# A change to a kernel

A Trainium2 kernel in raw Bass. Each change is traced through the code before it is run; then its result is given, and at the end why.

## The inputs

From the reference program:

~~~python
D_MODEL = 1024
BATCH = 1
SEQ = 256
DEPTH = 2
SC_GROUPS = 8
SC_WIDTH = 512
SC_WIDTH_CONV = 3
CF_GROUPS = 8
CF_WIDTH = 512
CF_WIDTH_CONV = 31
EV_IN = 3 * SC_WIDTH + 2 * CF_WIDTH
EV_OUT_IN = SC_WIDTH + CF_WIDTH
LRU_HEADS = 8
LRU_WIDTH = 512
LRU_BLOCK = LRU_WIDTH // LRU_HEADS
LRU_CONV = 4
LRU_C = 8.0
DIL_PATTERNS = ((128, 1), (512, 4), (2048, 16))
N_DIL_GROUPS = len(DIL_PATTERNS)
DIL_HEADS = 4
DIL_HEAD_DIM = 64
DIL_OUT = DIL_HEADS * DIL_HEAD_DIM
DIL_QKV = N_DIL_GROUPS * DIL_OUT
ATTN_BLOCK = 128
OD_IN = 2 * LRU_WIDTH + 3 * DIL_QKV
OD_OUT_IN = LRU_WIDTH + DIL_OUT
D_FF = 2816
FFN_CONV = 3
N_EVEN = (DEPTH + 1) // 2
N_ODD = DEPTH // 2
EPS = 1e-6
N_HEADS = 8
HEAD_DIM = 128
N_KV_HEADS = 2
Q_PER_KV = N_HEADS // N_KV_HEADS
ATTN_WIDTH = N_HEADS * HEAD_DIM
KV_WIDTH = N_KV_HEADS * HEAD_DIM
IDX_HEADS = 8
IDX_DIM = 64
TOPK_MAX = 256
Q_BLOCK = 128
ROPE_THETA = 500000.0
ROPE_FRACTION = 4
SSD_EXPAND = 2
SSD_INNER = SSD_EXPAND * D_MODEL
SSD_GROUPS = 4
def setup_inputs(seed=0):
    out = dict(first_inputs(seed))
    for name, value in second_inputs(seed + 1).items():
        if name != "x":
            out[name + "_2"] = value
    return out
def setup_inputs(seed=0):
    import zlib
    import numpy as np
    out = dict(_drawn_inputs(seed))
    spreads = {}
    factors = {'ev_cf_conv_b': 2.984,
     'ev_cf_ln_b': 5.711,
     'od_lru_ba': 8.0,
     'od_lru_bx': 8.0,
     'od_q_norm_g': 7.817,
     'od_k_norm_g': 8.0,
     'ffn_conv_b': 5.003,
     'norm_mix_w_2': 2.769,
     'ssd_conv_b_2': 7.348,
     'ssd_norm_w_2': 5.156,
     'norm_ffn_w_2': 3.585,
     'ffn_conv_b_2': 7.187,
     'norm_final_w_2': 8.061,
     'ssd_d_2': 4.177}
    for name, (base, spread) in spreads.items():
        noise = np.random.default_rng([zlib.crc32(name.encode()), seed]).standard_normal(out[name].shape)
        drawn = base * np.exp(spread * noise) if base else spread * noise
        out[name] = __import__('jax').numpy.asarray(drawn.astype(out[name].dtype))
    for name, factor in factors.items():
        out[name] = (out[name] * factor).astype(out[name].dtype)
    return out
~~~

## The kernel

This version passes the check below. Parts that the changes do not touch are left out, as marked.

~~~python
from contextlib import ExitStack
import numpy as np
import concourse.bass as bass
from concourse import mybir
F32 = mybir.dt.float32
F32R = mybir.dt.float32r
ALU = mybir.AluOpType
ACT = mybir.ActivationFunctionType
AX_X = mybir.AxisListType.X
P = 128
T = 256
D = 1024
# ... lines 13 to 15 left out
ROUND_AHEAD, SPLIT_AHEAD = 3, 2
# ... lines 17 to 32 left out
HID = 14
# ... lines 34 to 39 left out
XI = 2048
XCH = XI // P
SH, SG, SN = 32, 4, 128
# ... lines 43 to 46 left out
IN_SPLITS = (NH * HD, NKV * HD, NKV * HD, IH * ID, ID, IH, XI, XBC, SH, D, D)
# ... lines 48 to 54 left out
def starts(stages, at):
    where = {}
    for name, n in stages:
        where[name] = at
# ... lines 59 to 64 left out
COUNT = dict(FIRST + SECOND)
# ... lines 66 to 71 left out
def columns(parts):
    where, at = {}, 0
    for name, n in parts:
        where[name] = at
# ... lines 76 to 86 left out
CCOL, NCONST = columns([
# ... lines 88 to 94 left out
class Slab:
# ... lines 96 to 101 left out
    def ahead(self, by):
        return Slab(self.sems, self.number + by) if self.number + by < SLABS else None
# ... lines 104 to 122 left out
class Chain:
    def __init__(self, eng, sem, base=0):
        self.eng, self.sem, self.base, self.n = eng, sem, base, 0
    def link(self, ins):
        self.n += 1
        ins.then_inc(self.sem, 1)
        self.eng.wait_ge(self.sem, self.base + self.n)
SOFTPLUS_LINKS = 14
LAM_LINKS = SOFTPLUS_LINKS + 2
DT_LINKS = SOFTPLUS_LINKS + 2
IX_LINKS = 2 * (IH + 1 + 2 * (TOPK // 8) + 2)
def build(nc, dram):
    ctx = ExitStack()
    with ctx:
        def sb(name, shape, dtype=F32):
            return ctx.enter_context(nc.sbuf_tensor(name, shape, dtype))
# ... lines 139 to 225 left out
        s.dt_e = sem("dt_e")
        s.dt_chain = sem("dt_chain")
        s.dt_tr = sem("dt_tr")
        s.dt_tok = sem("dt_tok")
# ... lines 230 to 247 left out
        s.xt_tr = sem("xt_tr")
        s.xt_copied = sem("xt_copied")
        s.a_exp = sem("a_exp")
        s.cum_hi = sem("cum_hi")
        s.cum_lo = sem("cum_lo")
        s.ident_r = sem("ident_r")
# ... lines 254 to 257 left out
        s.ssd_exp = sem("ssd_exp")
        s.ssd_m = sem("ssd_m")
# ... lines 260 to 285 left out
        def hid_at(c, n=1):
            near = c < KC
            part = slice(c, c + n) if near else slice(c - KC, c - KC + n)
            return [(hid_hi, hid_lo) if near else (hid_hi_far, hid_lo_far)][0], part
        def hid_parts(c, n=1):
            (hi, lo), part = hid_at(c, n)
            return hi[:, part, :], lo[:, part, :]
        par = sb("par", [P, NPARAM, 1])
        cst = sb("cst", [P, NCONST])
        std = sb("std", [P, 2, 2 * T])
        eps = sb("eps", [P, 1])
# ... lines 297 to 305 stand in the diff
        sqf = sq[:, :, :].rearrange("p c t -> p (c t)")
        lin = [psum(f"lin{i}", [P, 2, T]) for i in range(RING)]
        stat = psum("stat", [P, 2 * T])
        logit = psum("logit", [P, 4, T])
        tr = psum("tr", [P, 2 * T])
        def cut(at, chunks):
            return arena[:, at * T:(at + chunks) * T].rearrange("p (c t) -> p c t", t=T)
# ... lines 313 to 329 left out
        q2, k2, v2, qi2, ki2 = cut(0, 8), cut(8, 2), cut(10, 2), cut(12, 4), cut(16, 1)
# ... lines 331 to 333 left out
        xtok = [[arena[:, at * T:(at + 2) * T] for at in tile_at] for tile_at in ((12, 14, 8, 10), (57, 59, 61, 63))]
        gates = arena[:, 17 * T:33 * T].rearrange("p (m g t) -> p m g t", g=2, t=T)
# ... lines 336 to 338 left out
        dtb = cut(71, 3)
        m_buf = arena[:, 0:6 * T].rearrange("p (b c) -> p b c", b=4)
        cbm = arena[:, 6 * T:6 * T + T + P]
# ... lines 342 to 346 left out
        seg_e = sqf[:, 3 * T:6 * T].rearrange("p (b c) -> p b c", b=2)
        y_raw = sq[:, 6:8, :]
        ident = cst[:, CCOL["ident"]:CCOL["ident"] + P]
# ... lines 350 to 355 left out
        def slab_at(stage, n, l=None):
            return Slab(s, AT[stage] + n if l is None else AT2[stage] + l * PER_LAYER + n)
# ... lines 358 to 361 left out
        XT_ORDER = ((1, 0), (0, 0), (1, 1), (0, 1), (1, 2), (1, 3), (0, 2), (0, 3))
        def split_lo(eng, slab, half):
            if slab is None:
                return
            slab.wait_hi(eng, half)
            part = slice(0, slab.width)
            eng.tensor_tensor(w_lo[slab.slot][:, half, part], w_raw[slab.slot][:, half, part],
                              w_hi[slab.slot][:, half, part].bitcast(F32), ALU.subtract).then_inc(s.w_lo[half], 1)
        def take_over(eng, stage, half, l=None):
            eng.wait_ge(s.w_lo[half], slab_at(stage, 0, l).number + SPLIT_AHEAD)
        def lo_part(eng, lo, whole, hi):
            return eng.tensor_tensor(lo, whole, hi.bitcast(F32), ALU.subtract)
        MERGED = (8, 9, 10, 11, 12, 13, 0, 1)
# ... lines 375 to 382 left out
        def _(sp):
            def stream(stage, l=None):
                def body(slab, n, j):
                    at = n if l is None else l * COUNT[stage] + n
# ... lines 387 to 405 left out
        def _(pool):
            def norm_lo(n, chunks, whole):
                for c in chunks:
                    pool.wait_ge(s.h_hi, DC * n + c + 1)
                    pool.wait_ge(s.h_f32, DC * n + c + 1)
                    lo_part(pool, h_lo[:, c, :], whole[:, c, :], h_hi[:, c, :]).then_inc(s.h_lo_p, 1)
            def add_squares(n, j):
# ... lines 413 to 415 left out
                pool.tensor_tensor(sq[:, 0:2, :], sq[:, 0:2, :], sq[:, 2 * j:2 * j + 2, :], ALU.add).then_inc(s.norm_pre, 1)
# ... lines 417 to 431 left out
            def weights(stage, l=None, both=False):
                def body(slab, n, j):
                    split_lo(pool, slab.ahead(SPLIT_AHEAD), 0)
                    if both:
                        split_lo(pool, slab.ahead(SPLIT_AHEAD), 1)
                if both:
                    take_over(pool, stage, 1, l)
                slabs(stage, body, l)
            def ffn(f, n, l=None):
                sfx, base = stage_ffn(f, l)
                def up(off):
                    def body(slab, n, j):
                        hi, lo = hid_parts(n)
                        pool.wait_ge(s.hid_hi, base + off + n + 1)
                        lo_part(pool, lo, prod[:, j % 2:j % 2 + 1, :], hi).then_inc(s.hid_split, 1)
                    return body
                slabs("upA" + sfx, up(0), l)
                slabs("upB" + sfx, up(UP_A), l)
# ... lines 450 to 455 stand in the diff
                nc.gpsimd.memset(prod[:, b, :], 0.0).then_inc(s.hid_split, 1)
            add_squares(0, 1)
            add_squares(0, 2)
            for n in range(SPLIT_AHEAD):
                split_lo(pool, Slab(s, n), 0)
            norm_lo(0, range(DC // 2), sq)
            for stage in ("ev_cf", "ev_sc", "ev_b"):
                weights(stage, both=True)
            residual("ev_out", 1)
            ffn(0, 2)
            weights("od_lru")
            weights("od_qk", both=True)
            weights("od_v", both=True)
            residual("od_out", 3)
            ffn(1, 4)
            for l in range(2):
                weights("kidtwi", l, both=True)
# ... lines 473 to 480 stand in the diff
                    t, kv = u // 2, u % 2
                    out = (slice(None), slice(kv * QPK, (kv + 1) * QPK), slice(t * P, t * P + P))
# ... lines 483 to 486 left out
                    lo_part(pool, hid_lo[out], raw, hid_hi[out]).then_inc(s.a_lo, 1)
# ... lines 488 to 490 left out
                def gates_weights(slab, n, j):
                    if n >= 1:
# ... lines 493 to 500 stand in the diff
                    at = 4 * (g % 2)
                    pool.tensor_tensor(sq[:, at:at + 2, :], sq[:, at:at + 2, :], sq[:, at + 2:at + 4, :], ALU.add)\
# ... lines 503 to 505 left out
                for g in range(SG):
                    split_lo(pool, slab_at("pa", g, l).ahead(SPLIT_AHEAD), 0)
                    if g + 2 < SG:
                        bn_add(g + 2)
                weights("ps", l)
# ... lines 511 to 513 left out
        def _(pe):
# ... lines 515 to 693 left out
            def at_logits(u):
                head, t = u // 2, u % 2
                lo = 64 * (head % 2)
# ... lines 697 to 712 left out
            for u in range(2 * DIL_H):
                head, t = u // 2, u % 2
                lo = 64 * (head % 2)
# ... lines 716 to 728 left out
                for b in range(nb):
                    where = tr[:, b * P:b * P + P] if b < 4 else stat[:, T + (b - 4) * P:T + (b - 3) * P]
                    g, st = b // (t + 1), b % (t + 1)
                    at = g * (t + 1) * P + st * P
# ... lines 733 to 746 left out
            def layer(l):
                rope_unit = [0]
                def swap(which, n, stage, at=0):
                    r = rope_unit[0]
                    rope_unit[0] += 1
                    slab_at(stage, at, l).wait_released(pe)
# ... lines 753 to 758 left out
                def index_products(b):
# ... lines 760 to 762 left out
                    for i in range(4):
                        head = 4 * half + i
                        lo = 64 * (head % 2)
# ... lines 766 to 788 left out
                def da_logits(u):
                    t, kv = u // 2, u % 2
                    n = (t + 1) * P
                    for i in range(QPK):
                        mm = nc.tensor.matmul(logit[:, i, 0:n], q2[:, kv * QPK + i, t * P:t * P + P],
                                              k2[:, kv, 0:n], start=True, stop=True)
                    mm.then_inc(s.da_logits, 1)
                def dt_by_token():
                    pe.wait_ge(s.dt_chain, DT_LINKS * (l + 1))
                    pe.wait_ge(s.wi_copied, l + 1)
                    for i, row in enumerate((0, 2)):
                        for t in range(2):
                            mm = nc.tensor.transpose(tr[:, (2 * i + t) * SH:(2 * i + t + 1) * SH],
                                                     dtb[0:SH, row, t * P:t * P + P], ident[0:SH, 0:SH])
# ... lines 803 to 810 stand in the diff
                slabs("xbc", xbc_slab, l)
                def by_token(b):
                    t, quarter = XT_ORDER[b]
                    if b == 0:
                        pe.wait_ge(s.xbc_silu, 12 * (l + 1))
                    else:
                        pe.wait_ge(s.xt_copied, 8 * l + b)
                    for i in range(4):
                        mm = nc.tensor.transpose(stat[:, i * P:i * P + P], xbc[:, 4 * quarter + i, t * P:t * P + P], ident)
                    mm.then_inc(s.xt_tr, 1)
                for u in range(4):
# ... lines 822 to 826 left out
                    if u == 0:
                        pe.wait_ge(s.dt_tok, l + 1)
                    else:
                        pe.wait_ge(s.da_out, 4 * l + u)
                    if t == 1:
                        pe.wait_ge(s.xt_copied, 8 * l + 2 * u)
# ... lines 833 to 839 left out
                    for st in range(t + 1):
                        mm = nc.tensor.matmul(tr[:, :], v2[:, st, kv * P:kv * P + P], pt[:, st, 0:4 * P],
                                              start=(st == 0), stop=(st == t))
                    mm.then_inc(s.da_pv, 1)
                    by_token(2 * u)
                    slab_products(slab_at("z", 2 * u + 1, l), h_op)
                    by_token(2 * u + 1)
                def running_sums(c):
# ... lines 848 to 857 stand in the diff
                running_sums(0)
                pe.wait_ge(s.da_out, 4 * l + 4)
                for c in range(XCH):
                    where = (tr, stat)[c % 2]
# ... lines 862 to 864 left out
                    if c % 4 == 0:
                        g = c // 4
                        bank_read()
                        nc.tensor.matmul(where[:, 0:T], xbc[:, XCH + g, 0:P], xbc[:, XCH + SG + g, :],
                                         start=True, stop=True)
                        nc.tensor.matmul(where[:, T:T + P], xbc[:, XCH + g, P:T], xbc[:, XCH + SG + g, P:T],
# ... lines 871 to 873 left out
                    if c % 2 == 0:
                        slab_products(slab_at("gates", c // 2, l), h_op)
# ... lines 876 to 888 stand in the diff
                    slab_products(slab_at("pa", g, l), hid_op())
                    pe.wait_ge(s.bn_pre, SG * l + g + 1)
                    for k in range(2):
                        mm = nc.tensor.matmul((tr, stat)[g % 2][:, 0:T], const("mean512"),
# ... lines 893 to 905 left out
        def _(act):
# ... lines 907 to 922 left out
            def norm_root(n):
                act.wait_ge(s.norm_sum, n + 1)
                nc.scalar.activation(std[:, 0, 0:T], stat[:, 0:T], ACT.Sqrt, bias=eps[:, :]).then_inc(s.norm_std, 1)
            def norm(n):
                for c in range(DC):
                    act.wait_ge(s.h_f32, DC * n + c + 1)
                    nc.scalar.activation(h_hi[:, c, :], sq[:, c, :], ACT.Copy).then_inc(s.h_hi, 1)
# ... lines 930 to 954 left out
            def ffn(f, n, l=None):
                sfx, base = stage_ffn(f, l)
                def hid_round(c):
                    act.wait_ge(s.ffn_prod, base + c + 1)
                    hi, lo = hid_parts(c % HID)
                    nc.scalar.activation(hi, prod[:, c % HID % 2:c % HID % 2 + 1, :], ACT.Copy).then_inc(s.hid_hi, 1)
# ... lines 961 to 1019 left out
            def sc_copy(slab, n, j):
                done(slab)
                nc.scalar.activation(sc_c[:, n, :], lin[slab.bank][:, 0, :], ACT.Copy)
                nc.scalar.activation(sc_x[:, n, :], lin[slab.bank][:, 1, :], ACT.Copy).then_inc(s.bank_free[slab.bank], 1)
# ... lines 1024 to 1036 left out
            nc.scalar.activation(hid_hi[:, 0:NC4, :], sc_acc[:, :, :], ACT.Copy).then_inc(s.y_sc_hi, 1)
# ... lines 1038 to 1042 left out
            nc.scalar.activation(std[:, 0, 0:T], tr[:, 0:T], ACT.Sqrt, bias=eps[:, :]).then_inc(s.ln_std, 1)
# ... lines 1044 to 1051 left out
            nc.scalar.activation(small[:, 8:12], small[:, 4:8], ACT.Exp, scale=-1.0).then_inc(s.lam_e, 1)
# ... lines 1053 to 1066 left out
            def qk_root(n):
# ... lines 1068 to 1070 left out
                nc.scalar.activation(std[:, n % 2, :], stat[:, :], ACT.Sqrt, bias=eps[:, :]).then_inc(s.qk_std, 1)
# ... lines 1072 to 1099 left out
            def at_exp(u):
                n = DIL_G * (u % 2 + 1) * P
                act.wait_ge(s.at_max, u + 1)
                nc.scalar.activation(score[:, u % 2, 0:n], score[:, u % 2, 0:n], ACT.Exp,
                                     bias=small[:, 16 + u:17 + u], accum_out=small[:, 24 + u:25 + u]).then_inc(s.at_exp, 1)
            at_exp(0)
            act.wait_ge(s.lru_y, 1)
            nc.scalar.activation(hid_hi[:, 0:NC4, :], lru_hs[:, :, :], ACT.Copy).then_inc(s.lru_y_hi, 1)
            v_copy(2)
            at_exp(1)
            for u in range(2 * DIL_H):
                head, t = u // 2, u % 2
                lo = 64 * (head % 2)
# ... lines 1113 to 1115 left out
                ins = nc.scalar.activation(pt1[u % 2][:, 0:first], tr[:, 0:first], ACT.Copy)
                if n > first:
                    ins = nc.scalar.activation(pt1[u % 2][:, first:n], stat[:, T:T + n - first], ACT.Copy)
                ins.then_inc(s.at_pt, 1)
                act.wait_ge(s.at_pv, u + 1)
                nc.scalar.activation(acc[lo:lo + 64, 0, head // 2, t * P:t * P + P], at_bank[u % 2][lo:lo + 64, 0, 0:P],
                                     ACT.Copy).then_inc(s.at_out, 1)
                if u + 2 < 2 * DIL_H:
                    at_exp(u + 2)
            act.wait_ge(s.at_out, 2 * DIL_H)
            nc.scalar.activation(hid_hi[:, NC4:NC4 + 2, :], acc[:, 0, :, :], ACT.Copy).then_inc(s.att_hi, 1)
# ... lines 1127 to 1133 stand in the diff
                    r = rope_unit[0]
                    rope_unit[0] += 1
                    if r >= 2:
                        act.wait_ge(s.rope_done, 8 * l + r - 1)
                    return nc.scalar.activation(rope_raw[:, r % 2, 0:chunks, :], lin[slab.bank][:, 0:chunks, :], ACT.Copy)
# ... lines 1139 to 1141 left out
                nc.scalar.activation(dscr[0:SH + IH, 2, :], lin[slab.bank][0:SH + IH, 1, :], ACT.Identity,
                                     bias=pcol2(l, "dt_bias")[0:SH + IH, :]).then_inc(s.bank_free[slab.bank], 1)
                nc.scalar.activation(small[0:SH, 40:41], pcol2(l, "a_log")[0:SH, :], ACT.Exp).then_inc(s.a_exp, 1)
                act.wait_ge(s.dt_abs, l + 1)
                nc.scalar.activation(dscr[0:SH, 3, :], dscr[0:SH, 3, :], ACT.Exp, scale=-1.0).then_inc(s.dt_e, 1)
# ... lines 1147 to 1149 left out
                def rectified(b):
                    n = (b // 2 + 1) * P
                    act.wait_ge(s.ix_mm, 4 * l + b + 1)
                    nc.scalar.activation(ix_rel[:, b, :, 0:n], logit[:, :, 0:n], ACT.Relu).then_inc(s.ix_rel, 1)
                rope_copy(slab_at("qi", 0, l))
                act.wait_ge(s.wi_tr, l + 1)
                nc.scalar.activation(small[:, 42:58], tr[:, 0:2 * IH], ACT.Copy).then_inc(s.wi_copied, 1)
# ... lines 1157 to 1159 left out
                    rope_copy(slab_at("q", n, l))
                    rectified(n)
# ... lines 1162 to 1171 stand in the diff
                    for i in range(QPK):
                        ins = nc.scalar.activation(da_score[u % 2][:, i, 0:n], da_score[u % 2][:, i, 0:n], ACT.Exp,
                                                   bias=small[:, 16 + i:17 + i], accum_out=small[:, 24 + i:25 + i])
                    ins.then_inc(s.da_exp, 1)
                def xbc_silu(n):
                    slab_at("xbc", n, l).wait_released(act)
# ... lines 1178 to 1183 stand in the diff
                        ins = nc.scalar.activation(acc[:, j % 2, i, :], lin[slab.bank][:, i, :], ACT.Identity,
                                                   bias=pcol2(l, "ssd_b", 2 * n + i),
# ... lines 1186 to 1191 left out
                slabs("xbc", xbc_conv, l)
                xbc_silu(COUNT["xbc"] - 1)
# ... lines 1194 to 1203 stand in the diff
                    for st in range(t + 1):
                        nc.scalar.activation(pt[:, st, 0:4 * P], (tr, stat)[st][:, :], ACT.Copy).then_inc(s.da_pt, 1)
# ... lines 1206 to 1209 left out
                    z_silu(slab, 2 * u)
                    act.wait_ge(s.da_pv, 4 * l + u + 1)
# ... lines 1212 to 1222 stand in the diff
                    slab = slab_at("gates", n, l)
                    nc.scalar.activation(gates[:, n, :, :], lin[slab.bank][:, :, :], ACT.Sigmoid)\
                        .then_inc(s.bank_free[slab.bank], 1)
                for m in range(XCH // 2):
                    for head in range(4 * m, 4 * m + 4):
                        i = head % 2
                        act.wait_ge(s.ssd_seg, SH * l + head + 1)
                        nc.scalar.activation(seg_e[:, i, :], seg[:, i, :], ACT.Exp).then_inc(s.ssd_exp, 1)
                    done(slab_at("gates", m, l))
# ... lines 1232 to 1237 left out
                def bn_round(g):
                    act.wait_ge(s.bn_chain, 2 * (SG * l + g) + 2)
                    part = h_hi[:, 4 * g:4 * g + 4, :] if g < 2 else hid_hi[:, 4 * g - 8:4 * g - 4, :]
                    nc.scalar.activation(part, zs[:, 4 * g:4 * g + 4, :], ACT.Copy).then_inc(s.bn_hi, 1)
# ... lines 1242 to 1258 left out
                def merge_round(slab, n, j):
                    if n < 6:
                        done(slab)
                    if n >= 4:
                        slab.wait_released(act)
                        at = MERGED[2 * j]
# ... lines 1265 to 1274 left out
        def _(dve):
            tt, stt, ts = nc.vector.tensor_tensor, nc.vector.scalar_tensor_tensor, nc.vector.tensor_scalar
            def norm(n, gain, stage=None, l=None):
                norm_root(n)
                for c in range(DC):
                    stt(sq[:, c, :], x[:, c, :], gain(c), std[:, 0, 0:T], ALU.mult, ALU.mult).then_inc(s.h_f32, 1)
                norm_lo(n, range(DC // 2, DC), sq)
                if stage is not None:
                    weights(slab_at(stage, COUNT[stage] - 1, l))
# ... lines 1284 to 1298 stand in the diff
            def norm_lo(n, chunks, whole):
                for c in chunks:
                    dve.wait_ge(s.h_hi, DC * n + c + 1)
                    dve.wait_ge(s.h_f32, DC * n + c + 1)
                    lo_part(nc.vector, h_lo[:, c, :], whole[:, c, :], h_hi[:, c, :]).then_inc(s.h_lo_v, 1)
# ... lines 1304 to 1343 left out
            def ffn(f, l=None):
                sfx, base = stage_ffn(f, l)
                def up(off):
                    def body(slab, n, j):
# ... lines 1348 to 1370 left out
                        tt(prod[:, b, :], sil[:, b, :], value, ALU.mult).then_inc(s.ffn_prod, 1)
# ... lines 1372 to 1382 left out
            chain = Chain(dve, s.lam_chain)
# ... lines 1384 to 1438 left out
            lo_part(nc.vector, hid_lo[:, 0:NC4, :], sc_acc[:, :, :], hid_hi[:, 0:NC4, :]).then_inc(s.y_sc_lo, 1)
# ... lines 1440 to 1443 left out
            for i in range(2):
                part = slice(2 * i, 2 * i + 2)
                tt(diff[:, part, :], diff[:, part, :], std[:, 0, 0:T].unsqueeze(1).to_broadcast([P, 2, T]), ALU.mult)\
                    .then_inc(s.ln_scaled, 1)
            for c in range(NC4):
                dve.wait_ge(s.u_ready, c + 1)
                lo_part(nc.vector, hid_lo[:, NC4 + c, :], sq[:, c, :], hid_hi[:, NC4 + c, :]).then_inc(s.u_lo, 1)
            take_over(dve, "ev_out", 1)
            add_residual("ev_out", None, 1)
            ffn(0)
            norm(2, lambda c: pcol("mix_g1", c), "dnB0")
            dve.wait_ge(s.loaded_later, 64)
# ... lines 1456 to 1462 stand in the diff
                weights(slab)
                dve.wait_ge(s.lru_t0, n + 1)
# ... lines 1465 to 1476 left out
            for n in range(COUNT["od_qk"]):
                qk_norm(n)
                if n == 3:
# ... lines 1480 to 1484 left out
                    stt(lru_m[:, :, :], lru_m[:, :, :], 1.0, lru_th[:, :, :], ALU.add, ALU.mult).then_inc(s.lru_m2, 1)
# ... lines 1486 to 1505 left out
            tt(lru_hs[:, :, :], lru_hs[:, :, :], lru_gate[:, :, :], ALU.mult).then_inc(s.lru_y, 1)
            for u in range(2 * DIL_H):
# ... lines 1508 to 1516 left out
                if u == 0:
                    dve.wait_ge(s.lru_y_hi, 1)
                    lo_part(nc.vector, hid_lo[:, 0:NC4, :], lru_hs[:, :, :], hid_hi[:, 0:NC4, :]).then_inc(s.lru_y_lo, 1)
            dve.wait_ge(s.att_hi, 1)
            lo_part(nc.vector, hid_lo[:, NC4:NC4 + 2, :], acc[:, 0, :, :], hid_hi[:, NC4:NC4 + 2, :]).then_inc(s.att_lo, 1)
# ... lines 1522 to 1524 left out
            def layer(l):
# ... lines 1526 to 1530 left out
                def rope(out, chunks, which):
                    r = rope_unit[0]
                    rope_unit[0] += 1
                    base = 8 * 2 * l + 2 * r
                    raw, part = rope_raw[:, r % 2, 0:chunks, :], rope_t[:, 0, 0:chunks, :]
                    cos, sin = (const(f"{f}_{which}", T).unsqueeze(1).to_broadcast([P, chunks, T])
                                for f in ("cos", "sin"))
                    dve.wait_ge(s.rope_rot, 8 * l + r + 1)
                    tt(out, raw, cos, ALU.mult).then_inc(s.rope_chain, 1)
                    tt(part, stat[:, 0:chunks * T].rearrange("p (c t) -> p c t", t=T), sin, ALU.mult)\
# ... lines 1541 to 1558 stand in the diff
                    n = (t + 1) * P
                    row = ix_sc[:, 0, 0:n]
                    b = 2 * t + half
                    dve.wait_ge(s.ix_rel, 4 * l + b + 1)
                    for i in range(4):
                        head, rel = 4 * half + i, ix_rel[:, b, 2 * (i % 2) + i // 2, 0:n]
                        w = small[:, 42 + t * IH + head:43 + t * IH + head]
                        if head == 0:
                            ix.link(ts(row, rel, w, None, ALU.mult))
# ... lines 1568 to 1586 left out
                rope(k2[:, :, :], 2, "attn")
                weights(slab_at("q", 0, l))
                rounds = TOPK // 8
                for n in range(4):
                    rope(q2[:, 2 * n:2 * n + 2, :], 2, "attn")
                    weights(slab_at("q", n + 1, l) if n < 3 else slab_at("v", 0, l))
                    if n < 2:
                        index_scores(0, n)
                    elif n == 2:
                        top_eights(0, range(0, rounds // 2))
# ... lines 1597 to 1602 stand in the diff
                    dve.wait_ge(s.da_logits, 4 * l + u + 1)
                    if u >= 2:
                        dve.wait_ge(s.da_tr, 4 * l + u - 1)
                    sc4 = da_score[u % 2][:, :, 0:n]
                    for i in range(QPK):
                        ins = stt(sc4[:, i, :], logit[:, i, 0:n], HD ** -0.5, sel[:, t, 0:n], ALU.mult, ALU.add)
                    ins.then_inc(s.da_masked, 1)
                    dve.wait_ge(s.da_masked, 4 * l + u + 1)
                    nc.vector.tensor_reduce(small[:, 16:20], sc4, AX_X, ALU.max, negate=True).then_inc(s.da_max, 1)
                dc = Chain(dve, s.da_chain, 4 * l)
                def da_probs(u):
                    sc4 = da_score[u % 2][:, :, 0:(u // 2 + 1) * P]
                    dve.wait_ge(s.da_exp, 4 * l + u + 1)
                    dc.link(nc.vector.reciprocal(small[:, 32:36], small[:, 24:28]))
                    for i in range(QPK):
                        ins = ts(sc4[:, i, :], sc4[:, i, :], small[:, 32 + i:33 + i], None, ALU.mult)
                    ins.then_inc(s.da_p, 1)
# ... lines 1620 to 1625 stand in the diff
                               5 * (12 * l + n), s.bank_free[slab.bank])
                    if n < 2:
                        index_scores(1, n)
                    elif n < 2 + rounds:
                        top_eights(1, range(n - 2, n - 1))
                    elif n == 2 + rounds:
# ... lines 1632 to 1634 left out
                    if n == 7:
                        da_probs(0)
# ... lines 1637 to 1649 stand in the diff
                    dve.wait_ge(s.ssd_abc, XCH * l + c + 1)
                    for t, (lo, n) in enumerate(((0, T), (T, P))):
# ... lines 1652 to 1664 stand in the diff
                    dve.wait_ge(s.ssd_y, XCH * l + c + 1)
                    stt(y_raw[:, j % 2, :], xbc[:, c, :], pcol2(l, "ssd_d", c), (tr, stat)[j % 2][:, 0:T],
                        ALU.mult, ALU.add).then_inc(s.ssd_raw, 1)
                def ssd_group(g, first):
                    dve.wait_ge(s.ssd_cb, SG * l + g + 1)
                    tt(cbm[:, 0:T], tr[:, 0:T], const("tril", T + P)[:, 0:T], ALU.mult)
                    tt(cbm[:, T:T + P], tr[:, T:T + P], const("tril", T + P)[:, T:], ALU.mult).then_inc(s.ssd_cbm, 1)
                    dve.wait_ge(s.ssd_cbm, SG * l + g + 1)
                    for j in range(4):
# ... lines 1674 to 1683 stand in the diff
                ssd_out(XCH - 1, 3)
# ... lines 1685 to 1691 stand in the diff
                    tt(merged[:, 2 * n:2 * n + 2, :], lin[slab.bank][:, :, :], gates[:, 2 * n:2 * n + 2, 0, :], ALU.mult)\
                        .then_inc(s.bank_free[slab.bank], 1)
                def bn_rest(g):
                    dve.wait_ge(s.bn_hi, SG * l + g + 1)
                    part = (slice(None), slice(4 * (g % 2), 4 * (g % 2) + 4), slice(None))
                    lo, hi = (h_lo, h_hi) if g < 2 else (hid_lo, hid_hi)
                    lo_part(nc.vector, lo[part], zs[:, 4 * g:4 * g + 4, :], hi[part]).then_inc(s.bn_lo, 1)
                for g in range(SG):
                    pa(slab_at("pa", g, l), g)
# ... lines 1701 to 1711 left out
                def merged_rest(j):
                    dve.wait_ge(s.merged_hi, 4 * l + j + 1)
                    hi, lo = hid_parts(MERGED[2 * j], 2)
# ... lines 1715 to 1744 left out
def constants():
# ... lines 1746 to 1767 left out
    for t in range(2):
        rows, n = slice(t * P, (t + 1) * P), (t + 1) * P
# ... lines 1770 to 1772 left out
    after = (k >= q).astype(np.float32)
# ... lines 1774 to 1781 left out
def tile(n, at=0):
    return np.arange(at + n * P, at + n * P + P)
def pair(a, b, at=0, at_b=None):
    return np.concatenate([tile(a, at), tile(b, at if at_b is None else at_b)])
def pairs(n, at=0):
# ... lines 1787 to 1799 left out
def kernel(**inputs):
# ... lines 1801 to 1819 left out
    at = np.cumsum((0,) + IN_SPLITS)
# ... lines 1821 to 1858 left out
    for n, w in enumerate((i["od_lru_wa"][0], i["od_lru_wx"][0])):
        for head in range(8):
            lo = 64 * (head % 2)
# ... lines 1862 to 1870 left out
~~~

## The check

Each version is built for the chip and then run in the instruction-level simulator with its race detector on. The run must end, and the outputs must be finite and agree with the reference within bounds. A version can fail by a data race, a semaphore race, a deadlock, NaN or inf, wrong values, a read of memory that it has not written, or a refusal by the build. The simulator fills memory that was never written with NaN and refuses most reads of bytes that still belong to an earlier tile.

## Change 1, to the kernel above

~~~diff
--- before.py
+++ after.py
@@ -297,9 +297,8 @@
         acc = sb("acc", [P, 2, 2, T])
         sil = std[:, :, T:2 * T]
         score = arena[:, 57 * T:65 * T].rearrange("p (b n) -> p b n", b=2)
-        cum_hi = sb("cum_hi", [SH, T], F32R)
-        cum_lo = sb("cum_lo", [SH, T], F32R)
-        ident_r = sb("ident_r", [SH, SH], F32R)
+        cum_parts = sb("cum_parts", [P, T], F32R)
+        ident_r = sb("ident_r", [P, SH], F32R)
         dt_tok_sb = sb("dt_tok_sb", [P, 4 * SH])
         dt_tok = dt_tok_sb[:, :].rearrange("p (i t h) -> p i t h", i=2, t=2)
         small = sb("small", [P, 64])
@@ -450,6 +449,8 @@
                 take_over(pool, "dnB" + sfx, 0, l)
                 residual("dnB" + sfx, n, l)
             nc.gpsimd.memset(eps[:, :], EPS)
+            nc.gpsimd.memset(cum_parts[2 * SH:P, :], 0.0)
+            nc.gpsimd.memset(ident_r[2 * SH:P, :], 0.0)
             nc.gpsimd.memset(u_pad[:, :, 0:CF_TAPS - 1], 0.0)
             nc.gpsimd.memset(t_pad[:, :, 0:SC_TAPS - 1], 0.0).then_inc(s.pads, 1)
             for b in range(2):
@@ -473,8 +474,6 @@
                 weights("qi", l, both=True)
                 for stage in ("k", "q", "v", "xbc"):
                     weights(stage, l)
-                pool.wait_ge(s.cum_hi, l + 1)
-                lo_part(pool, cum_lo[:, :], dtb[0:SH, 2, :], cum_hi[:, :]).then_inc(s.cum_lo, 1)
                 for u in range(4):
                     split_lo(pool, slab_at("z", 2 * u, l).ahead(SPLIT_AHEAD), 0)
                     split_lo(pool, slab_at("z", 2 * u + 1, l).ahead(SPLIT_AHEAD), 0)
@@ -493,8 +492,6 @@
                         ssd_gate(2 * n - 1, 1)
                     ssd_gate(2 * n, 0)
                     split_lo(pool, slab.ahead(SPLIT_AHEAD), 0)
-                    split_lo(pool, slab.ahead(SPLIT_AHEAD), 1)
-                take_over(pool, "gates", 1, l)
                 slabs("gates", gates_weights, l)
                 def bn_add(g):
                     pool.wait_ge(s.bn_sq, SG * l + g + 1)
@@ -803,8 +800,9 @@
                     mm.then_inc(s.dt_tr, 1)
                 def xbc_slab(slab, n, j):
                     slab_products(slab, h_op)
+                    if n == 2:
+                        dt_by_token()
                     if n == 0:
-                        dt_by_token()
                         pe.wait_ge(s.rope_done, 8 * l + 8)
                         pe.wait_ge(s.ix_rel, 4 * l + 4)
                         da_logits(0)
@@ -848,10 +846,8 @@
                     if c >= 2:
                         pe.wait_ge(s.ssd_seg, SH * l + 2 * c - 2)
                     for i in range(2):
-                        head = ident_r[:, 2 * c + i:2 * c + i + 1].to_broadcast([SH, P])
-                        out = logit[:, 2 * (c % 2) + i, :]
-                        nc.tensor.matmul(out, head, cum_hi[:, :], start=True, stop=False)
-                        mm = nc.tensor.matmul(out, head, cum_lo[:, :], start=False, stop=True)
+                        head = ident_r[:, 2 * c + i:2 * c + i + 1].to_broadcast([P, P])
+                        mm = nc.tensor.matmul(logit[:, 2 * (c % 2) + i, :], head, cum_parts[:, :], start=True, stop=True)
                     mm.then_inc(s.ssd_abc, 1)
                 pe.wait_ge(s.ident_r, 1)
                 pe.wait_ge(s.cum_lo, l + 1)
@@ -876,13 +872,13 @@
                     if c == 0:
                         pe.wait_ge(s.xt_copied, 8 * l + 8)
                     bank_read()
-                    for head in (2 * c, 2 * c + 1):
-                        lo = 64 * (head % 2)
-                        pe.wait_ge(s.ssd_m, SH * l + head + 1)
-                        by_tok = [xtok[t][head // 8][:, head % 8 * 64:head % 8 * 64 + 64] for t in range(2)]
-                        nc.tensor.matmul(where[lo:lo + 64, 0:T], by_tok[0], m_buf[:, head % 4, 0:T], start=True, stop=False)
-                        mm = nc.tensor.matmul(where[lo:lo + 64, P:T], by_tok[1], m_buf[:, head % 4, T:T + P],
-                                              start=False, stop=True)
+                    pe.wait_ge(s.ssd_m, SH * l + 2 * c + 2)
+                    for t, (to, of) in enumerate(((slice(0, T), slice(0, T)), (slice(P, T), slice(T, T + P)))):
+                        for head in (2 * c, 2 * c + 1):
+                            lo = 64 * (head % 2)
+                            by_tok = xtok[t][head // 8][:, head % 8 * 64:head % 8 * 64 + 64]
+                            mm = nc.tensor.matmul(where[lo:lo + 64, to], by_tok, m_buf[:, head % 4, of],
+                                                  start=(t == 0), stop=(t == 1))
                     mm.then_inc(s.ssd_y, 1)
                 pe.wait_ge(s.a_lo, 4 * (l + 1))
                 for g in range(SG):
@@ -1127,7 +1123,10 @@
             residual("od_out", 3, lambda c: pcol("ffn_g1", c))
             ffn(1, 4)
             act.wait_ge(s.loaded_later, 64)
-            nc.scalar.activation(ident_r[:, :], ident[0:SH, 0:SH], ACT.Copy).then_inc(s.ident_r, 1)
+            for i in range(2):
+                rows = slice(i * SH, (i + 1) * SH)
+                ins = nc.scalar.activation(ident_r[rows, :], ident[rows, rows], ACT.Copy)
+            ins.then_inc(s.ident_r, 1)
             def layer(l):
                 rope_unit = [0]
                 def raw_copy(slab, chunks):
@@ -1162,10 +1161,6 @@
                 slab = slab_at("v", 0, l)
                 done(slab)
                 nc.scalar.activation(v2[:, :, :], lin[slab.bank][:, :, :], ACT.Copy).then_inc(s.bank_free[slab.bank], 1)
-                act.wait_ge(s.dt_tr, l + 1)
-                nc.scalar.activation(dt_tok_sb[:, :], tr[:, 0:4 * SH], ACT.Copy).then_inc(s.dt_tok, 1)
-                act.wait_ge(s.dt_chain, DT_LINKS * (l + 1))
-                nc.scalar.activation(cum_hi[:, :], dtb[0:SH, 2, :], ACT.Copy).then_inc(s.cum_hi, 1)
                 def da_exp(u):
                     n = (u // 2 + 1) * P
                     act.wait_ge(s.da_max, 4 * l + u + 1)
@@ -1178,6 +1173,12 @@
                     nc.scalar.activation(xbc[:, 2 * n:2 * n + 2, :], acc[:, n % 2, :, :], ACT.Silu).then_inc(s.xbc_silu, 1)
                 def xbc_conv(slab, n, j):
                     done(slab)
+                    if n == 0:
+                        act.wait_ge(s.dt_chain, DT_LINKS * (l + 1))
+                        nc.scalar.activation(cum_parts[0:SH, :], dtb[0:SH, 2, :], ACT.Copy).then_inc(s.cum_hi, 1)
+                    if n == 3:
+                        act.wait_ge(s.dt_tr, l + 1)
+                        nc.scalar.activation(dt_tok_sb[:, :], tr[:, 0:4 * SH], ACT.Copy).then_inc(s.dt_tok, 1)
                     if n >= 2:
                         act.wait_ge(s.xbc_silu, 12 * l + n - 1)
                     for i in range(2):
@@ -1194,10 +1195,6 @@
                 def z_silu(slab, n):
                     nc.scalar.activation(zs[:, 2 * n:2 * n + 2, :], lin[slab.bank][:, :, :], ACT.Silu)\
                         .then_inc(s.bank_free[slab.bank], 1)
-                def by_token(b):
-                    t, quarter = XT_ORDER[b]
-                    act.wait_ge(s.xt_tr, 8 * l + b + 1)
-                    nc.scalar.activation(xtok[t][quarter], stat[:, :], ACT.Copy).then_inc(s.xt_copied, 1)
                 for u in range(4):
                     t = u // 2
                     act.wait_ge(s.da_tr, 4 * l + u + 1)
@@ -1212,11 +1209,9 @@
                     if u >= 2:
                         act.wait_ge(s.a_lo, 4 * l + u - 1)
                     nc.scalar.activation(acc[:, u % 2, :, :], tr[:, :], ACT.Copy).then_inc(s.da_out, 1)
-                    by_token(2 * u)
                     slab = slab_at("z", 2 * u + 1, l)
                     slab.wait_done(act)
                     z_silu(slab, 2 * u + 1)
-                    by_token(2 * u + 1)
                     weights_hi(slab.ahead(ROUND_AHEAD))
                 def gate_sig(n):
                     act.wait_ge(s.ssd_raw, XCH * l + 2 * n + 2)
@@ -1284,15 +1279,23 @@
             def weights(slab, halves=(1,)):
                 for half in halves:
                     split_lo(dve, slab.ahead(SPLIT_AHEAD), half)
-            def softplus(chain, out, arg, mag, e, scratch):
+            def softplus(chain, out, arg, e, scratch):
+                softplus_ratio(chain, e, scratch)
+                softplus_series(chain, scratch, (13, 11, 9, 7, 5, 3))
+                softplus_sum(chain, out, arg, e, scratch)
+            def softplus_ratio(chain, e, scratch):
                 a, b = scratch
                 chain.link(ts(a, e, 2.0, None, ALU.add))
                 chain.link(nc.vector.reciprocal(b, a))
                 chain.link(tt(e, e, b, ALU.mult))
                 chain.link(tt(a, e, e, ALU.mult))
                 chain.link(ts(b, a, 1.0 / 15.0, None, ALU.mult))
-                for odd in (13, 11, 9, 7, 5, 3):
+            def softplus_series(chain, scratch, odds):
+                a, b = scratch
+                for odd in odds:
                     chain.link(stt(b, b, 1.0 / odd, a, ALU.add, ALU.mult))
+            def softplus_sum(chain, out, arg, e, scratch):
+                a, b = scratch
                 chain.link(stt(b, b, 1.0, e, ALU.add, ALU.mult))
                 chain.link(ts(a, arg, 0.0, None, ALU.max))
                 chain.link(stt(out, b, 2.0, a, ALU.mult, ALU.add))
@@ -1456,7 +1459,7 @@
             chain.link(stt(small[:, 4:8], lam, -1.0, lam, ALU.mult, ALU.max))
             ts(small[:, 12:16], lam, -1.0, None, ALU.mult)
             dve.wait_ge(s.lam_e, 1)
-            softplus(chain, small[:, 4:8], small[:, 12:16], None, small[:, 8:12], (small[:, 58:62], small[:, 32:36]))
+            softplus(chain, small[:, 4:8], small[:, 12:16], small[:, 8:12], (small[:, 58:62], small[:, 32:36]))
             chain.link(ts(small[:, 0:4], small[:, 4:8], -8.0, None, ALU.mult))
             assert chain.n == LAM_LINKS
             def lru_conv(slab, n, j):
@@ -1541,18 +1544,24 @@
                         .then_inc(s.rope_chain, 1)
                     dve.wait_ge(s.rope_chain, base + 2)
                     tt(out, out, part, ALU.add).then_inc(s.rope_done, 1)
-                rope(ki2[:, :, :], 1, "idx")
                 dt, adt, cum = (dtb[0:SH, i, :] for i in range(3))
                 arg, mag = dscr[0:SH, 2, :], dscr[0:SH, 3, :]
                 slab_at("kidtwi", 0, l).wait_released(dve)
                 stt(mag, arg, -1.0, arg, ALU.mult, ALU.max).then_inc(s.dt_abs, 1)
-                dve.wait_ge(s.dt_e, l + 1)
+                rope(ki2[:, :, :], 1, "idx")
                 ch = Chain(dve, s.dt_chain, DT_LINKS * l)
-                softplus(ch, dt, arg, None, mag, (adt, cum))
-                dve.wait_ge(s.a_exp, l + 1)
-                ch.link(ts(adt, dt, small[0:SH, 40:41], -1.0, ALU.mult, ALU.mult))
-                ch.link(nc.vector.tensor_tensor_scan(cum, adt, adt, 0.0, ALU.add, ALU.min))
-                assert ch.n == DT_LINKS
+                def step_sizes(n):
+                    if n == 0:
+                        dve.wait_ge(s.dt_e, l + 1)
+                        softplus_ratio(ch, mag, (adt, cum))
+                    elif n < 3:
+                        softplus_series(ch, (adt, cum), ((13, 11, 9), (7, 5, 3))[n - 1])
+                    else:
+                        softplus_sum(ch, dt, arg, mag, (adt, cum))
+                        dve.wait_ge(s.a_exp, l + 1)
+                        ch.link(ts(adt, dt, small[0:SH, 40:41], -1.0, ALU.mult, ALU.mult))
+                        ch.link(nc.vector.tensor_tensor_scan(cum, adt, adt, 0.0, ALU.add, ALU.min))
+                        assert ch.n == DT_LINKS
                 ix = Chain(dve, s.ix_chain, IX_LINKS * l)
                 dve.wait_ge(s.wi_copied, l + 1)
                 def index_scores(t, half):
@@ -1597,6 +1606,7 @@
                     else:
                         top_eights(0, range(rounds // 2, rounds))
                         selection(0)
+                    step_sizes(n)
                 def da_mask(u):
                     t = u // 2
                     n = (t + 1) * P
@@ -1620,6 +1630,9 @@
                 def xbc_taps(slab, n, j):
                     b = j % 2
                     weights(slab)
+                    if n == 1:
+                        dve.wait_ge(s.cum_hi, l + 1)
+                        lo_part(nc.vector, cum_parts[SH:2 * SH, :], cum, cum_parts[0:SH, :]).then_inc(s.cum_lo, 1)
                     dve.wait_ge(s.xbc_t0, 12 * l + n + 1)
                     older_taps([acc[:, b, i, :] for i in range(2)], [lin[slab.bank][:, i, :] for i in range(2)],
                                SSD_TAPS, lambda k, i: pcol2(l, "ssd_w", k * XBC_CH + 2 * n + i), s.xbc_tap,
@@ -1637,13 +1650,23 @@
                 assert COUNT["xbc"] > 2 + rounds
                 slabs("xbc", xbc_taps, l)
                 assert ix.n == IX_LINKS
+                def stepped(b):
+                    t, quarter = XT_ORDER[b]
+                    dve.wait_ge(s.xt_tr, 8 * l + b + 1)
+                    by_head = (P, 8, XI // SH)
+                    out, of = (a.rearrange("p (h n) -> p h n", h=8) for a in (xtok[t][quarter], stat[:, :]))
+                    tt(out, of, dt_tok[:, 0, t, 8 * quarter:8 * quarter + 8].unsqueeze(2).to_broadcast(by_head), ALU.mult)\
+                        .then_inc(s.xt_copied, 1)
+                dve.wait_ge(s.dt_tok, l + 1)
                 for u in range(4):
                     if u < 3:
                         da_mask(u + 1)
                     weights(slab_at("z", 2 * u, l))
                     if u < 3:
                         da_probs(u + 1)
+                    stepped(2 * u)
                     weights(slab_at("z", 2 * u + 1, l))
+                    stepped(2 * u + 1)
                 dve.wait_ge(s.dt_tok, l + 1)
                 def ssd_seg(c, j, i):
                     head = 2 * c + i
@@ -1652,13 +1675,11 @@
                         ins = ts(seg[:, i, lo:lo + n], logit[:, 2 * (j % 2) + i, T - n:T], dt_tok[:, 1, t, head:head + 1],
                                  0.0, ALU.subtract, ALU.min)
                     ins.then_inc(s.ssd_seg, 1)
-                def ssd_m(c, j, i):
-                    head = 2 * c + i
-                    dve.wait_ge(s.ssd_exp, SH * l + head + 1)
-                    for t, (lo, n) in enumerate(((0, T), (T, P))):
-                        ins = stt(m_buf[:, 2 * (j % 2) + i, lo:lo + n], seg_e[:, i, lo:lo + n],
-                                  dt_tok[:, 0, t, head:head + 1], cbm[:, lo:lo + n], ALU.mult, ALU.mult)
-                    ins.then_inc(s.ssd_m, 1)
+                def ssd_m(c, j):
+                    dve.wait_ge(s.ssd_exp, SH * l + 2 * c + 2)
+                    at = 2 * (j % 2)
+                    tt(m_buf[:, at:at + 2, :], seg_e[:, :, :], cbm.unsqueeze(1).to_broadcast([P, 2, T + P]), ALU.mult)\
+                        .then_inc(s.ssd_m, 2)
                 def ssd_out(c, j):
                     if c >= 2:
                         dve.wait_ge(s.ssd_ydone, XCH * l + c - 1)
@@ -1674,10 +1695,11 @@
                         c = 4 * g + j
                         ssd_seg(c, j, 0)
                         ssd_seg(c, j, 1)
-                        ssd_m(c, j, 0)
-                        ssd_m(c, j, 1)
+                        ssd_m(c, j)
                         if j >= 1 or not first:
                             ssd_out(c - 1, j + 3)
+                        if j % 2:
+                            weights(slab_at("gates", c // 2, l))
                 ssd_group(0, True)
                 for g in range(1, SG):
                     ssd_group(g, False)
@@ -1685,7 +1707,6 @@
                 dve.wait_ge(s.ssd_raw, XCH * (l + 1))
                 dve.wait_ge(s.ssd_ydone, XCH * (l + 1) - 1)
                 tt(zs[:, XCH - 1, :], y_raw[:, 1, :], zs[:, XCH - 1, :], ALU.mult).then_inc(s.ssd_ydone, 1)
-                take_over(dve, "pa", 1, l)
                 def pa(slab, n):
                     weights(slab)
                     slab.wait_done(dve)
~~~

### Trace

**1. The diff in order.**
- Allocation: `cum_hi`, `cum_lo` become one `cum_parts` [128, T] F32R; `ident_r` becomes [128, 32].
- Pool setup: zeros in partitions 64 to 127 of both.
- Pool: the cum low part goes; half 1 of the gates split goes, with its `take_over`.
- PE: `dt_by_token` moves behind xbc slab 2; the running sum is one K=128 matmul; the y matmuls are reordered under one `ssd_m` wait.
- ACT: `ident_r` is copied in two row blocks; `cum_hi` moves to xbc n=0, `dt_tok` to n=3; the xtok copies go.
- DVE: softplus is split in three and spread over q n=0..3; cum low at xbc n=1; `stepped` writes xtok times dt; `ssd_m` takes two heads and increments by 2; gates half 1 is split here; `take_over(dve, "pa", 1, l)` goes.

**2. cum_parts, who writes each row?** Rows 0:32 come from the ACT copy (`cum_hi`), rows 32:64 from `lo_part(nc.vector, cum_parts[SH:2 * SH, :], cum, ...)`, rows 64:128 from the Pool memset: all 128 are written. `ident_r` rows 0:32 are ident[0:32,0:32], rows 32:64 are ident[32:64,32:64], both identities, the rest zero. For head h, the sum over k gives hi[h] + lo[h] + 0, the old pair of matmuls. The DVE op has both SBUF inputs starting at partition 0, so it is not an instruction with inputs in different quadrants; only its output starts at 32. ACT's first block has no increment of its own, but ACT is a strict FIFO and the second block carries it. The Pool memsets precede `t_pad`'s `pads` increment and all later Pool splits. Each Q7 core runs its own share in order, so a later Pool completion covers them, and PE consumes Pool's low parts long before `running_sums`.

**3. Is a Pool memset legal on F32R?** Its destination is SBUF, which Pool can write, and 0.0 is the same bits in either format. The Trainium skill does not say whether a float32r memset is accepted. This stays as a small build risk.

**4. Softplus pieces.** Ratio 5 links, series 3+3, sum 3: 14, plus two is 16 = `DT_LINKS`. Calls at n=0,1,2,3 give 5, 8, 11, 16. The scratch rows `adt`, `cum` carry over between calls, and every link waits on its own count, so a following read is ordered. The LRU call drops its `None` and matches (chain, out, arg, e, scratch). `dt_abs` now precedes the rope, but ACT only waits for it before its exp, and `rope` waits on `rope_rot`, which does not need the exp. `dscr` rows 2 and 3 live through q n=3; its placement is left out, so an alias cannot be judged.

**5. dt_by_token after slab 2.** It waits `dt_chain` 16(l+1), finished by DVE before xbc. DVE at n=1 waits `cum_hi`; ACT gives that at n=0 after slab 0. ACT at n=3 first has PE's slab 3 done, hence `dt_tr`. PE at u=0 waits `dt_tok` before tr is overwritten. No cycle. The read of `dtb` row 2 at DVE n=1 is earlier than Pool's old one behind all its xbc splits.

**6. stepped: values.** Out is [128, 512] viewed as 8 heads by 64; XI//SH = 64. Quarter q covers channels 512q, heads 8q..8q+7, and the dt slice is the same. Each partition is a source token, as in the old `ssd_m` scalar, so x·dt times (e·cb) equals the old product. One input is PSUM, one SBUF: legal.

**7. stepped: order and stat.** PE's `by_token(b)` for b≥1 waits `xt_copied` b, now DVE's count. At u=2 the probability transposes into stat wait 4, and DVE has then read b=0..3. ACT reads stat only after `da_tr`, behind that wait, so DVE and ACT do not meet in that bank. At u=3, b=6 writes chunks 8..9 (`k2`) and b=7 chunks 10..11 (`v2`): both come after an `xt_tr` issued behind pv(3), and matmuls complete in order. At c=0 PE waits `xt_copied` 8 before the y matmuls.

**8. Could the z loop lock?** DVE at u runs da_probs(u+1), then stepped(2u). da_probs(u+1) needs ACT's da_exp(u+1), which needs logits u+1. PE's `by_token(2u+1)` waits stepped(2u). If logits u+1 were issued only after that wait, this would stop. Nothing printed after pv issues logits, and ACT's tail after `da_out` has no da_exp. In the passing code ACT's by_token(2u) was also behind everything earlier in its iteration, da_exp(u+1) included if it stands in lines 1206 to 1209, and PE waited on it equally. The printed order leaves no cycle; the logits call itself is in a left-out line.

**9. Two-head ssd_m.** m_buf is 6T/4 = 384 = T+P wide, and seg_e 3T/2 = 384; cbm broadcasts to [128, 2, 384]. At c=0 it waits `ssd_exp` 2, at c=7 16, at c=15 32 (plus 32l). Slots are 2(j%2): c overwrites c-2's, and ssd_out(c-2), run in iteration c-1, waited for `ssd_y`. The seg_e overwrite by head 2c+2 waits `ssd_seg`, which DVE raises after ssd_m(c). Total increments are 16×2 = 32 = SH, and PE waits 2c+2. The Trainium skill lists compute increments as 1, yet a count above 1 is only an immediate here; a refusal is possible, not shown.

**10. y matmuls in one bank.** Order: head 2c on partitions 0:64 start, head 2c+1 on 64:128 start, then both accumulate on P:T. The second start clears bits only in quadrants 2 and 3, so group one in quadrants 0 and 1 keeps its bits. Both use K=128, so no different row tiles write the bank. In `running_sums` the second start clears bits of a finished output, not its data.

**11. Gates half 1 on DVE.** Odd c splits ahead of gates c//2: c=1 splits gates 2, c=7 gates 5, c=15 pa 1. PE needs gates m at c=2m; DVE split it at c=2m-3. At c=3 DVE needs gates 3 rounded, which ACT does at gates 0, if `done` rounds ahead; that precedes head 4's exp. z slabs 6 and 7 supply gates 0 and 1. DVE now owns half 1 from z to pa, so both removed handovers had nothing left to order; the next layer's Pool `take_over` stays. All 8 gates slabs are covered.

**12. Weighing.** No race, lock or wrong value appears on any printed line. The riskiest access is DVE's write of xtok over `v2` at b=7, closed by `xt_tr` behind pv(3). What remains is a refusal by the build: the F32R memset first, the increment by 2 next; then an unseen alias of `dscr`. The forecast is a pass.

Verdict before the run: it passes the check (chance of passing: 73 in 100).

### Result

The version was refused by the build.

~~~text
AssertionError: memset: ap has dtype dt.float32r, which MEMSET cannot write (the compiler back end fails NEFF generation with NCC_IXCG864, an ISA check); memset a float32 bitcast of the access pattern instead, ap.bitcast(dt.float32), which fills it with the constant's float32 bits (a float32r matmul truncates the low 12 mantissa bits of whatever the tile holds)
  line 1889, in kernel: build(nc, dram)
  line 404, in build: @block.gpsimd
  line 452, in _: nc.gpsimd.memset(cum_parts[2 * SH:P, :], 0.0)
~~~

## Trying a fix

Step 3 named this build risk. The message puts NCC_IXCG864 on line 452, the `cum_parts` memset, whose dtype is float32r. The `ident_r` memset after it has the same slip. Both need a float32 view; zero has identical bits, so the tiles can stay F32R.

~~~diff
--- before.py
+++ after.py
@@ -450,6 +450,6 @@
                 residual("dnB" + sfx, n, l)
             nc.gpsimd.memset(eps[:, :], EPS)
-            nc.gpsimd.memset(cum_parts[2 * SH:P, :], 0.0)
-            nc.gpsimd.memset(ident_r[2 * SH:P, :], 0.0)
+            nc.gpsimd.memset(cum_parts[2 * SH:P, :].bitcast(F32), 0.0)
+            nc.gpsimd.memset(ident_r[2 * SH:P, :].bitcast(F32), 0.0)
             nc.gpsimd.memset(u_pad[:, :, 0:CF_TAPS - 1], 0.0)
             nc.gpsimd.memset(t_pad[:, :, 0:SC_TAPS - 1], 0.0).then_inc(s.pads, 1)
~~~

Both memsets now write float32 zeros over the same partitions 64 to 127, so the K=128 product still has zero rows there. No tile, count or wait changes. The remaining risk is a fault that the refusal hid: the increment of `ssd_m` by 2, the interleaved y groups in one bank, or an ordering that rests on left-out lines. A pass remains the likelier outcome. Chance of passing: 77 in 100.

The patched version failed with a data race.

~~~text
RaceCondition: Serialization hazard (Pool instruction with Q7 core 4 writing SBUF partitions 64-79 then Pool instruction with Q7 core 0 writing SBUF partitions 64-79): the earlier instruction is Pool instruction #5 and engine Pool is only synchronized with Pool instructions through #4 when the current instruction issues; two Q7 cores both reading, or both writing, the same 16 SBUF partitions at the same time can corrupt data and hang the Pool engine (seen on trn2 hardware). Make the Pool engine wait for the earlier instruction's completion before it issues the current one.
Earlier instruction:
I-1151 :  PL Memset out=[dt.float32@eps_set:[[1, 128], [1, 1]]] mode=Const constant=897988541 
Current instruction:
I-1152 :  PL Memset out=[dt.float32@cum_parts_set+16384:[[256, 64], [1, 256]]] mode=Const constant=0 
~~~

### A second try, on top of the first

The refusal over the dtype is gone; the run reaches a race that it hid. The `eps` memset, I-1151, spans 128 partitions from 0, so partitions 64-79 belong to core 4. The `cum_parts` memset, I-1152, starts at 64, and cores are counted from there, so core 0 writes 64-79. Pool has waited only through #4, and `eps` is #5. Program order does not hold one core behind another. The `ident_r` memset starts at 64 too, and `u_pad`, from 0, follows it, so the slip would show again there. A repair must order both changes of start or remove them. Clearing both tiles from partition 0 gives each partition the same core throughout and needs no new semaphore; ACT and DVE overwrite rows 0:64 later.

~~~diff
--- before.py
+++ after.py
@@ -450,6 +450,6 @@
                 residual("dnB" + sfx, n, l)
             nc.gpsimd.memset(eps[:, :], EPS)
-            nc.gpsimd.memset(cum_parts[2 * SH:P, :].bitcast(F32), 0.0)
-            nc.gpsimd.memset(ident_r[2 * SH:P, :].bitcast(F32), 0.0)
+            nc.gpsimd.memset(cum_parts[:, :].bitcast(F32), 0.0)
+            nc.gpsimd.memset(ident_r[:, :].bitcast(F32), 0.0)
             nc.gpsimd.memset(u_pad[:, :, 0:CF_TAPS - 1], 0.0)
             nc.gpsimd.memset(t_pad[:, :, 0:SC_TAPS - 1], 0.0).then_inc(s.pads, 1)
~~~

`eps`, the two tiles and `u_pad` now all start at partition 0, so core 4 keeps partitions 64-79 across them. The new overlap is in rows 0:64, which ACT and DVE write only after both feed-forward blocks, likely ordered through `pads` and PE's waits on Pool's low parts. The increment of `ssd_m` by 2 is built by now; races or wrong values later in the layers remain possible. A pass is expected. Chance of passing: 77 in 100.

The patched version passed the check.

The pass confirms that bitcast fills starting at partition 0 clear both the refusal and the core hazard; the patched version was not run on a chip. It cures both faults and adds no wait. It gives up no part of the change and only clears rows 0:64 once more than their later writers need. The race detector accepted that overlap, for whose ordering the forecast relied partly on left-out lines. The first try had kept the start at partition 64, and its list of remaining risks did not name the hazard on the two lines that it edited.

## Why change 1 failed

The first rule comes from the message: MEMSET cannot write a float32r operand, but it can fill the same bytes through a float32 bitcast.

The second rule comes from the race message of the first try: two Q7 cores must not both read, or both write, the same 16 partitions at the same time, and cores are counted from the operand's start partition. The Trainium skill's GPSIMD page gives the ground: consecutive Pool instructions are not a barrier between the cores.

Before the change neither memset existed. `cum_hi`, `cum_lo` and `ident_r` had only `SH` rows, filled by ACT copies and a Pool subtract. The printed setup memsets, of `eps`, `u_pad`, `t_pad` and `prod`, all started at partition 0, so each core kept its partitions.

On a chip. The build refuses this version, so no program exists and nothing reaches a chip.

The trace in hindsight. Step 3 reached the right line and asked the right question, but left it open as "a small build risk". Its support was that 0.0 is "the same bits in either format", and equal bits do not make the operand's dtype legal for the opcode.

The printed code showed that the case was new: the F32R writers that the trace followed are ACT copies and `tensor_tensor` subtracts, and no other printed memset gives evidence of a float32r target. That did not prove a refusal, but it called for more weight than step 12 gave it.

Step 2 missed the second fault. "Each Q7 core runs its own share in order" serves for completion, but it says nothing of two cores meeting on one partition. With the slices starting at 64 between `eps` and `u_pad`, which start at 0, partitions change core. Step 12's "No race" on any printed line was therefore wrong.

Step 9 named a second possible refusal, `.then_inc(s.ssd_m, 2)`. The patched version keeps that line, so the check accepts it. The possible `dscr` alias of steps 4 and 12 also stays in the patched version, and the check found no fault there. The link counts of step 4 and the split order of step 11 hold.

To carry over. When a change adds a memset on a tile declared float32r, check the dtype of the access pattern that the memset receives, whatever the constant's bits. This build accepts the fill through a float32 bitcast. Check the start partition too: Pool compute instructions with no wait between them whose operands start at different partitions can put two Q7 cores on the same 16 partitions, even in different tiles. Where both cores read there, or both write, the instructions need a wait or an explicit drain between them, or a common start.
